# A change to a kernel

A Trainium2 kernel in raw Bass. Each change is traced through the code before it is run; then its result is given, and at the end why.

## The inputs

From the reference program:

~~~python
D_MODEL = 2048
BATCH = 1
SEQ = 256
DEPTH = 1
POOL_WIDTH = 1024
POOL_GROUPS = 4
POOL_WINDOWS = (2, 4, 8, 16)
POOL_GROUP_DIM = POOL_WIDTH // POOL_GROUPS
CONF_WIDTH = 1024
CONF_KERNEL = 31
SCONV_WIDTH = 1024
SCONV_KERNEL = 3
N_BRANCH = 3
OFF_POOL = POOL_WIDTH
OFF_CONF = OFF_POOL + 2 * CONF_WIDTH
OFF_SCONV = OFF_CONF + 3 * SCONV_WIDTH
D_IN = OFF_SCONV + N_BRANCH * D_MODEL
D_FF = 5504
FFN_KERNEL = 3
EPS = 1e-6
DEPTH_2 = 2
GRID_W = 64
CTX_LEN = 256
HD = 64
H_A = 8
D_A = H_A * HD
H_B = 12
HKV_B = 4
D_B = H_B * HD
KV_B = HKV_B * HD
H_C = 6
NOPE_C = 128
ROPE_DIM = 64
QK_C = NOPE_C + ROPE_DIM
V_C = 128
D_C = H_C * V_C
Q_LORA = 768
KV_LORA = 512
D_MIX = D_A + D_B + D_C
N_IN = 3 * D_A + D_B + 2 * KV_B + Q_LORA + KV_LORA + ROPE_DIM + D_MIX
NA_ROWS = 8
NA_COLS = 16
SW_WINDOW = 128
SW_BLOCK = 128
Q_BLOCK = 128
ROPE_BASE = 10000.0
ADA_SCALE = 0.5
NEG_INF = -1e30
_drawn_inputs = setup_inputs
def setup_inputs(seed=0):
    out = dict(first_inputs(seed))
    for name, value in second_inputs(seed + 1).items():
        if name != "x":
            out[name + "_2"] = value
    return out
def setup_inputs(seed=0):
    import zlib
    import numpy as np
    out = dict(_drawn_inputs(seed))
    spreads = {}
    factors = {'gate_b': 8.0,
     'pool_scale': 2.673,
     'conf_conv_b': 4.894,
     'conf_ln_g': 3.374,
     'conf_ln_b': 8.0,
     'ctx_2': 3.242,
     'norm_w_2': 8.0,
     'b_ada_2': 8.0,
     'qn_a_2': 8.0,
     'kn_a_2': 8.0,
     'rpb_a_2': 8.0,
     'qn_b_2': 8.0,
     'kn_b_2': 8.0,
     'sink_b_2': 8.0,
     'qa_norm_2': 8.0,
     'kva_norm_2': 8.0,
     'w_qb_2': 4.386,
     'qn_c_2': 8.0,
     'kn_c_2': 8.0}
    for name, (base, spread) in spreads.items():
        noise = np.random.default_rng([zlib.crc32(name.encode()), seed]).standard_normal(out[name].shape)
        drawn = base * np.exp(spread * noise) if base else spread * noise
        out[name] = __import__('jax').numpy.asarray(drawn.astype(out[name].dtype))
    for name, factor in factors.items():
        out[name] = (out[name] * factor).astype(out[name].dtype)
    return out
~~~

## The kernel

This version passes the check below. Parts that the changes do not touch are left out, as marked.

~~~python
from contextlib import ExitStack
import numpy as np
import concourse.bass as bass
from concourse import mybir
F32 = mybir.dt.float32
F32R = mybir.dt.float32r
ALU = mybir.AluOpType
ACT = mybir.ActivationFunctionType
AX_X = mybir.AxisListType.X
P = 128
D = 2048
S = 256
KD = D // P
# ... lines 14 to 16 left out
QW = 8 * P
# ... lines 18 to 21 left out
LATE = 3
# ... lines 23 to 32 left out
FF_CH = D_FF // P
FF_GROUP = 8
FF_GROUPS = FF_CH // FF_GROUP
FF_REST = FF_CH - FF_GROUPS * FF_GROUP
FF_K = 3
LAYERS = 2
HD = 64
H_A, H_B, HKV_B, H_C = 8, 12, 4, 6
QK_C = 192
NOPE = 128
Q_LORA, KV_LORA = 768, 512
SW_WINDOW = 128
GRID_W = 64
NA_ROWS, NA_COLS = 8, 16
NEG = -1e30
# ... lines 48 to 54 stand in the diff
    out, pos, cpos, a, n = [], 0, 0, 0, len(quarters)
    out = [dict(pre=[], mods=[], rows=[], fold=[], add=[]) for _ in range(n)]
    for t, (nq, m) in list(enumerate(zip(quarters, mods), 0)):
        if t == 0 and before:
            for _ in range(before):
                out[0]["pre"].append((pos, a))
                if a % 8 == 7:
                    for lag, what in zip(lags, ("rows", "fold", "add")):
                        out[min(lag, n - 1)][what].append(a // 8)
                pos, a = pos + 1, a + 1
        out[t].update(pos=pos, cpos=cpos, nq=nq)
        pos += nq
        cpos += nq
        for _ in range(m):
            out[t]["mods"].append((pos, a))
            if a % 8 == 7:
                for lag, what in zip(lags, ("rows", "fold", "add")):
                    out[min(t + 1 + lag, n - 1)][what].append(a // 8)
            pos, a = pos + 1, a + 1
    assert a % 8 == 0
    return out
FFN_WEAVE = [weave([2] * 2 * FF_GROUP + [1] * KD, m, lags=(0, 3, 4)) for m in MOD_GROUPS]
REST_WEAVE = weave([2] * 2 * FF_REST + [1] * KD, [0] * (2 * FF_REST + KD))
Z_SPLIT = [(2, 6, 8), (4, 5, 7)]
Z_BEFORE = 0
# ... lines 80 to 95 stand in the diff
          ("br_c", 48, 32), ("br_a", 48, 32), ("br_b", 48, 32), ("wo", 32, 16),
# ... lines 97 to 103 stand in the diff
_q = _t = 0
for _name, _nq, _nt in PHASES:
    Q0[_name], T0[_name] = _q, _t
    _q, _t = _q + _nq, _t + _nt
NQ = _q
def _banks():
    banks, free, last = [], [], {}
    for name, _, nt in PHASES:
        for t in range(nt):
            ts = len(banks)
            b = ts % 2 if name[:2] in ("za", "zb") else (ts + 2 * (name == "out0")) % BANKS
            if name == "mix" and t >= BANKS:
                b += BANKS
            banks.append(b)
            free.append(BANKS + last[b] + 1 if b in last else 1)
            last[b] = ts
# ... lines 120 to 122 left out
for _l in range(LAYERS):
    CHUNKS.update({Q0[f"kvb{_l}"] + _i: KV_LORA // P for _i in range(12)})
    CHUNKS.update({Q0[f"qb{_l}"] + _i: Q_LORA // P for _i in range(9)})
CHUNKS.update({Q0["ffn_rest"] + 4 * FF_REST + _i: FF_REST for _i in range(16)})
def _converted():
    of = []
    for name, nq, _ in PHASES:
        own = set()
        if name == "ffn":
            own = {FFN_AT[g] + pos for g in range(FF_GROUPS) for e in FFN_WEAVE[g] for pos, _ in e["mods"]}
# ... lines 133 to 140 stand in the diff
NC = len(SQ)
C0 = {name: next(c for c, s in enumerate(SQ) if s >= Q0[name]) for name, _, _ in PHASES}
FFN_C = 3 * KD
def used(s, d):
    return P * CHUNKS.get(s, 8) if isinstance(d, int) and d == 0 else QW
PARAMS = [("norm1_g", KD), ("norm2_g", KD), ("gate_b", 3 * KD), ("pool_scale", KB),
          ("conf_w", KB * CONF_K), ("conf_b", KB), ("ln_g", KB), ("ln_b", KB), ("sconv_w", KB * SCONV_K),
          ("ffn_w", FF_CH * 2 * FF_K), ("final_g", KD), ("norm_w", LAYERS * KD), ("b_ada", LAYERS * 3 * KD), ("cvec", KD * 2),
# ... lines 149 to 153 left out
for _name, _n in PARAMS:
    PO[_name] = _o
    _o += _n
# ... lines 157 to 160 left out
for _name, _n in CONSTS:
    CO[_name] = _o
    _o += _n
NCONST = _o
STAGES = ["centered", "third_cat", "acc_cat", "silu_c", "x_ffn"]
for _l in range(LAYERS):
    STAGES += [f"{_s}{_l}" for _s in ("gains", "a", "b", "c")] + ["out0"] * (_l == 0)
STAGES.remove("gains1")
STAGES.insert(STAGES.index("out0"), "gains1")
STAGE = {name: n + 1 for n, name in enumerate(STAGES)}
def repeat(eng, count, body, peel=0):
# ... lines 172 to 175 left out
    elif n == 1:
# ... lines 177 to 183 left out
def build(nc, stream, xT, ctxT, params, consts, natten, out):
# ... lines 185 to 187 left out
    at = {}
    top = [(nc.sbuf_base + 31) // 32 * 32]
    def region(name, size):
        at[name] = top[0]
        top[0] += (size + 31) // 32 * 32
        assert top[0] <= nc.sbuf_usable_end, (name, top[0], nc.sbuf_usable_end)
    def sb(name, shape, dt, where, off=0):
        return nc.alloc_sbuf_tensor_at(name, [P] + list(shape), dt, offset=at[where] + off)
    region("raw", SLOTS * QW * 4)
    region("whi", HI_SLOTS * QW * 4)
    region("x", KD * 2 * S * 4)
    region("hcat", KD * 4 * S * 4)
    region("q", 38 * KIB)
    region("consts", CO["invcount"] * 4)
    region("small", (96 * 2 + KD * 3 + 24 + LAYERS * H_B + S + 120) * 4)
    region("work", 16 * KIB)
    region("gate_mod", 3 * KD * 4)
    region("cs", KD * 32 * 4)
    region("crow", 2 * QW * 4 - KD * 32 * 4 - PO["final_g"] * 4 // 32 * 32)
    region("params", NPARAM * 4)
    region("halves_r", P * 4)
    raw = sb("raw", [SLOTS, QW], F32, "raw")
    wlo = sb("wlo", [SLOTS, QW], F32R, "raw")
    whi = sb("whi", [HI_SLOTS, QW], F32R, "whi")
    X = sb("X", [KD, 2 * S], F32, "x")
    hcat = sb("hcat", [KD, 4 * S], F32R, "hcat")
    thirdcat = sb("thirdcat", [KB, 2 * S], F32R, "q")
    glu = sb("glu", [KB, S], F32, "q", 16 * KIB)
    conv = sb("conv", [KB, S], F32, "q", 24 * KIB)
    qkv = sb("qkv", [12, 2 * S], F32, "q")
# ... lines 218 to 246 left out
    c_silu = sb("c_silu", [2, KD], F32, "gate_mod", 0)
    gate_half = sb("gate_half", [KD], F32, "gate_mod", 2 * KD * 4)
    gate0_half = sb("gate0_half", [2, C_CHUNKS], F32, "gate_mod", 2 * KD * 4)
# ... lines 250 to 272 left out
    def cv(name, a=0, b=None):
        n = dict(CONSTS)[name]
        return con[:, CO[name] + a:CO[name] + (n if b is None else b)]
    with ExitStack() as ctx:
# ... lines 277 to 331 left out
        gate0_mods = sem("gate0_mods")
# ... lines 333 to 379 left out
        def job(name, srcs, n, width, scale=(), cat=(), after=None, roped=False, eps=EPS, at_=None, pairs=None):
# ... lines 381 to 394 left out
        JOBS_OF = {}
# ... lines 396 to 399 left out
        def rst_of(j, p0=0, p1=P):
            w = jobs[j]["width"]
            if jobs[j]["at"]:
                return jobs[j]["at"][1][p0:p1]
            return cq_rst[p0:p1, 0:w] if jobs[j]["name"] == "cq" else rst[p0:p1, j % 2, 0:w]
        def sum_of(j):
            if jobs[j]["at"]:
                c = jobs[j]["at"][0]
                return psum[:, 7, c:c + S]
            return psum[:, 4 + j % 2, 0:jobs[j]["width"]]
# ... lines 410 to 412 left out
        def running(name, acc, c, dst, pairs=None, eps=EPS):
            job(name, [whole(acc)], D, S, eps=eps, at_=(c, dst), pairs=pairs)
        group("norm1", lambda: job("norm1", [whole(X[:, k, 0:S]) for k in range(KD)], D, S))
# ... lines 416 to 423 left out
        def layer_jobs(l):
# ... lines 425 to 427 left out
            def heads(base, count, pname, width, roped):
                for k in range(count):
                    ap = qkv[:, base + k, 0:width]
                    job(pname, [(ap, halves, 0, P)], HD, width, scale=[(ap, pv(pname, l), 0, P)], roped=roped)
# ... lines 432 to 439 left out
            def lora(name, base, count, pname, cat, first):
                w = chunks_w(l) if name == "cq" else 2 * S
                srcs = [whole(qkv[:, base + k, 0:w]) for k in range(count)]
                pieces = [(qkv[:, base + k, 0:w], [(0, w, pv(pname, count * l + k), None)], cat, first + k)
                          for k in range(count)]
                job(name, srcs, P * count, w, cat=pieces)
# ... lines 446 to 450 left out
        for l in range(LAYERS):
            for name, targets in ((f"b{l}", [qkv[:, k, 0:S] for k in range(8)]),
# ... lines 453 to 457 left out
        for l in range(LAYERS):
            for name, src, base, count in ((f"a{l}", qkv, 8, 4), (f"b{l}", qkv, 8, 2), (f"c{l}", qkv, 0, 6)):
                VTS_OF[name] = range(len(vts), len(vts) + count)
                vts += [(src[:, base + k, :], k * P) for k in range(count)]
        def projections(name, l):
            w = chunks_w(l)
            tiles_, items = [], {}
            def at_(u, *item):
                items.setdefault(u, []).append(item)
            def heads_at(js, tile0):
                for n, j in enumerate(js):
                    t = tile0 + n
                    lag = 3 if l and name == "a" else 2
                    at_(t + lag, "sum", j, 0, 1)
                    at_(t + lag, "fin", j)
                    if jobs[j]["roped"]:
                        at_(t + 3, "rope", ROPES_OF[f"{name}{l}"][n])
                    at_(t + 1, "sq", j, 0, 1, t)
                    at_(t + 1, "sqlo", j)
            if name in "ab":
# ... lines 478 to 484 stand in the diff
            else:
                for t in range(11):
                    tiles_.append((Q0[f"c{l}"] + (2 * t if l else C_WEAVE[t]["pos"]), 2, 8, hcat, 0, 2 * S if t < 5 else w, qkv, t + 6 if t < 5 else t - 5))
                for t in range(12):
                    tiles_.append((Q0[f"kvb{l}"] + t, 1, 4, ckvcat, 0, 2 * S, cqk if t < 6 else qkv, KN + t if t < 6 else t - 6))
                for t in range(9):
                    tiles_.append((Q0[f"qb{l}"] + t, 1, 6, hcat, 10, w, cqk, QROPE + t // 3 if t % 3 == 0 else 2 * (t // 3) + t % 3 - 1))
                k0, v0, q0_ = 11, 17, 23
                ckv, cq = JOBS_OF[f"ckv{l}"][0], JOBS_OF[f"cq{l}"][0]
                at_(4, "sq", ckv, 0, 4, 3)
                at_(5, "sum", ckv, 0, 4)
                at_(5, "fin", ckv)
                for m in range(5):
                    at_(6 + m, "cat", ckv, m)
                at_(9, "sq", cq, 0, 3, 7)
                at_(10, "sum", cq, 0, 3)
                at_(k0, "sq", cq, 3, 6, 10)
                at_(k0 + 1, "sum", cq, 3, 6)
                at_(k0 + 1, "fin", cq)
                at_(k0 + 1, "kpe")
                at_(k0 + 2, "rope", ROPES_OF[f"kpe{l}"][0])
                for m in range(7):
                    at_(k0 + 3 + m, "cat", cq, m)
                n0 = CSQS * l
                at_(k0, "csq", n0)
                at_(k0 + 2, "col", n0)
                for h in range(H_C):
                    at_(k0 + 1 + h, "csq", n0 + 1 + h)
                    at_(k0 + 2 + h, "col", n0 + 1 + h)
                for g in range(3):
                    at_(k0 + 3 + 2 * g, "kfin", g)
                    at_(k0 + 4 + 2 * g, "spread", g)
# ... lines 517 to 525 left out
            order = ("sum", "kpe", "fin", "rope", "vt", "cat", "col", "kfin", "spread", "qfin", "sq", "csq", "sqlo")
            for u in items:
                items[u].sort(key=lambda it: order.index(it[0]))
            steps = max(len(tiles_), max(items) + 1)
            return tiles_, [items.get(u, []) for u in range(steps)]
        CSQS = 16
        csqs = []
        for l in range(LAYERS):
            w_ = chunks_w(l)
            csqs.append(dict(l=l, src=qkv[:, 10, :], sel=halves[:, 0:1], col=24, width=2 * S, group=0, tile=4, psum=False))
            for h in range(H_C):
                csqs.append(dict(l=l, src=cqk[:, KN + h, :], sel=ones[:, 0:1], col=4 * (h % 2), width=2 * S, group=h // 2,
                                 tile=11 + h, psum=False))
            for i in range(9):
                t, m = i // 3, i % 3
                if m == 0:
                    csqs.append(dict(l=l, src=psum[:, BANK[T0[f"qb{l}"] + i], 0:w_], sel=halves[:, 0::HD],
                                     col=40, width=w_, group=3 + t, tile=23 + i, psum=True))
                else:
                    csqs.append(dict(l=l, src=cqk[:, 2 * t + m - 1, 0:w_], sel=ones[:, 0:1], col=32 + 4 * (m - 1), width=w_,
# ... lines 546 to 550 left out
        Y_PLACE = KD - Y_EARLY
# ... lines 552 to 556 left out
        def pair_of(l, kind, c, qt):
            q0 = P * qt
            ctx_q = qt >= 2
            k0, nk = (S, S) if ctx_q else (0, 2 * S)
            u = dict(no=len(pairs), kind=kind, c=c, nk=nk, k0=k0, q0=q0, bias=None, swa=None, sink=None,
# ... lines 562 to 591 left out
        def beside(kind, l):
            n, slots = len(PAIRS_OF[f"{kind}{l}"]), 4 * Z_SPLIT[l]["ab".index(kind) + 1]
            at = {2 + -(-p * (slots - 3) // (n + 1)): p for p in range(n + 2)}
# ... lines 595 to 611 left out
        def _(sp):
# ... lines 613 to 661 left out
        def _(act):
# ... lines 663 to 676 left out
            def squares(j, a, b):
                J = jobs[j]
                if J["name"] in SPLIT:
# ... lines 680 to 683 left out
                    act.activation(sq_hi[:, i + 1, 0:J["width"]], sq[:, i, 0:J["width"]], ACT.Copy).then_inc(sq_split, 1)
                    return
                for m in range(a, b):
                    ap, _, p0, p1 = J["srcs"][m]
# ... lines 688 to 691 left out
                    act.activation(sq[p0:p1, n % 4, 0:J["width"]], ap, ACT.Square).then_inc(sq_ready, 1)
# ... lines 693 to 696 left out
            def cat_hi_part(J, m):
                _, parts, cat, k = J["cat"][m]
# ... lines 699 to 706 left out
            def run_job(j):
                J = jobs[j]
# ... lines 709 to 714 left out
            def piece(n, nb, cat, k, c0):
                act.wait_ge(piece_ready, n + nb + 1)
                act.activation(pick(cat, k, c0, c0 + S), tmp[:, n % 2, 0:S], ACT.Copy).then_inc(piece_hi, 1)
# ... lines 718 to 774 left out
            for k in range(16):
                hi(C0["pool"] + k + AHEAD)
                if k % 2 == 1:
                    t = k // 2
                    act.wait_ge(weights_used, Q0["pool"] + k + SLOTS + 1)
# ... lines 780 to 799 left out
            for k in range(2):
                hi(C0["mix"] + k + AHEAD)
                act.wait_ge(weights_used, Q0["mix"] + k + SLOTS + 1)
# ... lines 803 to 850 left out
            def y_hi(l, g):
# ... lines 852 to 855 left out
                at = (a + Y_PLACE) % KD
                act.activation(hcat[:, at:at + b - a, 0:chunks_w(l)], X[:, a:b, 0:chunks_w(l)], ACT.Copy).then_inc(ycat_hi, 1)
# ... lines 858 to 873 left out
            def ffn(weave_, c0, cb, n, g=0, at_=None, wide=None):
                for t, e in enumerate(weave_):
                    if wide is not None and 0 < t <= 2 * n:
                        ts = T0["ffn"] + 32 * wide + t - 1
                        act.wait_ge(weights_used, SQ[c0 + weave_[t - 1]["cpos"] + 1] + SLOTS + 1)
                        act.wait_ge(psum_free, BANKS + ts - 1)
                        act.activation(tmp[:, (t - 1) % 2, S:2 * S], psum[:, BANK[ts], S:2 * S], ACT.Copy).then_inc(up_right, 1)
# ... lines 881 to 928 left out
            def projected(name, l):
                tiles_, items = projections(name, l)
# ... lines 931 to 939 left out
            def for_heads(todo, first, l):
                for it in sorted(todo, key=lambda it: it[0] not in ("sq", "csq")):
                    if it[0] == "fin":
                        root(it[1])
                    elif it[0] == "csq":
                        n, C = it[1], csqs[it[1]]
                        if n == CSQS * l:
                            ckv = jobs[JOBS_OF[f"ckv{l}"][0]]
                            act.wait_ge(cat_lo, ckv["cat0"] + len(ckv["cat"]))
# ... lines 949 to 954 left out
                        act.activation(csq[:, n % 4, 0:C["width"]], C["src"], ACT.Square).then_inc(csq_ready, 1)
# ... lines 956 to 991 left out
            def gate(l, z):
                name, t = Z_TILE[l][z]
                of_tile(ACT.Tanh, tmp, BANK[T0[name] + t], SQ[C0[name] + 2 * t + 1], 0, SIG[f"z{l}"] + z, 0,
                        width=chunks_w(l), scale=0.5)
            def z_beside(kind, l, carry):
                name, us = f"z{kind}{l}", PAIRS_OF[f"{kind}{l}"]
                at = beside(kind, l)
# ... lines 999 to 1013 left out
            for l in range(LAYERS):
# ... lines 1015 to 1020 left out
                for m in range(KD // 2):
                    pair(JOBS_OF[f"hx{l}"][0], m)
                    if l and m == 0:
                        act.wait_ge(x_tile, XT["out0"] + KD + 1)
                        act.wait_ge(rsq_used, RS["out0"] + KD + 1)
# ... lines 1026 to 1054 left out
                for t, e in enumerate(OUT_WEAVE):
                    for k in range(2 if t < KD - 1 else 1):
                        hi(C0["out0"] + 2 * t + k + AHEAD)
                    act.wait_ge(x_tile, XT["out0"] + t + 1)
                    act.wait_ge(rsq_used, RS["out0"] + t + 1)
# ... lines 1060 to 1064 left out
        def _(vec):
# ... lines 1066 to 1082 left out
            def cat_lo_part(J, m):
                ap, parts, cat, k = J["cat"][m]
# ... lines 1085 to 1093 left out
            def deviation(j):
                J = jobs[j]
# ... lines 1096 to 1110 left out
            def cat_chunk(j, m):
                J = jobs[j]
                if m < len(J["cat"]):
                    ap, parts, cat, k = J["cat"][m]
# ... lines 1115 to 1128 left out
            def pair(j, m, between=None):
                _, c = jobs[j]["pairs"]
# ... lines 1131 to 1355 left out
            def y_lo(l, g):
                a, b = YCAT[g]
                w, at = chunks_w(l), (a + Y_PLACE) % KD
                vec.wait_ge(ycat_hi, len(YCAT) * l + g + 1)
                vec.tensor_tensor(hcat[:, at:at + b - a, 2 * S:2 * S + w], X[:, a:b, 0:w],
                                  hcat[:, at:at + b - a, 0:w].bitcast(F32), ALU.subtract).then_inc(ycat_lo, 1)
            def mean_squares(l, g):
# ... lines 1363 to 1370 left out
                if g < 3:
                    own, other = psum[:, bank, 0:8], kpe_sum.unsqueeze(1).to_broadcast([P, 2, 4])
                else:
                    own, other = psum[:, bank, 32:40], psum[:, bank, 40:48].rearrange("p (h b) -> p h b", h=2)[:, :, 0:nb]
# ... lines 1375 to 1377 left out
                own = own.rearrange("p (h b) -> p h b", h=2)[:, :, 0:nb]
                vec.tensor_tensor(st, own, other, ALU.add).then_inc(col_used, 1)
# ... lines 1380 to 1441 left out
            def mod_rows(e, last, d):
                for b in e["rows"]:
# ... lines 1444 to 1456 left out
            def ffn(weave_, c0, q0, t0, cb, block0, n, g=0, at_=None, wide=None):
                for t, e in enumerate(weave_):
                    for k in range(e["nq"]):
                        lo(c0 + e["cpos"] + k + AHEAD)
                    if at_:
                        at_(t)
                    s = q0 + e["pos"] + e["nq"] - 1
# ... lines 1464 to 1492 left out
                    elif n < FF_GROUP or wide == FF_GROUPS - 2:
# ... lines 1494 to 1511 left out
                    pair(JOBS_OF["hc0"][0], m // 2)
            def last_extra(t):
                if t == 0:
                    pair(JOBS_OF["hc0"][0], KD // 2)
            ffn(REST_WEAVE, C0["ffn_rest"], Q0["ffn_rest"], T0["ffn_rest"], 0, 0, FF_REST, at_=rest_extra)
            for g in range(FF_GROUPS):
                ffn(FFN_WEAVE[g], C0["ffn"] + FFN_C * g, Q0["ffn"] + FFN_AT[g], T0["ffn"] + 32 * g,
# ... lines 1519 to 1527 stand in the diff
                    for c in range(2):
                        start = gate0_half[:, c, t:t + 1] if half_ else pv("b_ada", j)
                        total = ada_t[:, c, j:j + 1] if half_ else gate0_half[:, c, t:t + 1]
                        fence()
                        last = vec.tensor_tensor_reduce(psum[:, 6:8, :].rearrange("p b c -> p (b c)"), raw[:, s % SLOTS, :],
                                                        crow0[:, c, :], 1.0, start, ALU.mult, ALU.add, total)
                    last.then_inc(gate0_mods, 1)
            def square_low(j):
                w, i = jobs[j]["width"], 2 * (split_no(j) % 2)
                vec.wait_ge(sq_split, split_no(j) + 1)
                vec.tensor_tensor(sq_hi[:, i, 0:w], sq[:, i, 0:w], sq_hi[:, i + 1, 0:w].bitcast(F32),
                                  ALU.subtract).then_inc(sq_ready, 1)
            def projected(name, l):
                tiles_, items = projections(name, l)
# ... lines 1542 to 1549 stand in the diff
                    if nq == 2:
                        lo(SQ.index(s) + 1 + AHEAD)
                    w, dst, j = tiles_[u][5:8]
                    for it in items[u]:
                        if it[0] == "sqlo" and not low_by_pool(it[1]):
                            square_low(it[1])
                    tile_done(s + nq - 1, 0)
                    ps = psum[:, BANK[T0[f"{name}{l}"] + u], 0:w]
# ... lines 1558 to 1565 left out
                return items[len(tiles_):]
            def for_heads(todo, l, over=False):
                for it in todo:
                    if it[0] == "sqlo" and over and not low_by_pool(it[1]):
                        square_low(it[1])
                    elif it[0] == "fin":
# ... lines 1572 to 1574 left out
                    elif it[0] == "kpe":
                        vec.tensor_tensor(qk_weight, pv("kn_cn", l), pv("qn_cn", l), ALU.mult)
                        vec.tensor_scalar(cqk[:, KR, :], qkv[:, 10, :], pv("kn_cr", l), None, ALU.mult)
                        vec.drain().then_inc(rope_in, 1)
                    elif it[0] == "rope":
# ... lines 1580 to 1591 left out
                    elif it[0] == "cat":
                        cat_chunk(it[1], it[2])
                    elif it[0] in ("kfin", "qfin"):
                        mean_squares(l, it[1] + (3 if it[0] == "qfin" else 0))
                    elif it[0] == "spread":
                        scale_k(l, it[1])
            def maxima(no):
# ... lines 1599 to 1609 left out
                elif u["swa"] is not None:
# ... lines 1611 to 1616 left out
                if u["kind"] == "c":
                    qt = u["q0"] // P
                    vec.tensor_tensor(negmax, top_, q_minus[:, 2 * u["c"]:2 * u["c"] + 2, qt], ALU.mult).then_inc(max_ready, 1)
                elif u["sink"] is None:
# ... lines 1621 to 1652 left out
            def z_beside(kind, l, carry):
                name, us = f"z{kind}{l}", PAIRS_OF[f"{kind}{l}"]
                at = beside(kind, l)
# ... lines 1656 to 1680 left out
            for l in range(LAYERS):
# ... lines 1682 to 1686 left out
                    tile_done(Q0["out0"] + OUT_WEAVE[-1]["pos"] + 1, 0)
# ... lines 1688 to 1750 left out
                def row_products(e):
                    for pos, a in e["mods"]:
                        s, (t, half_) = Q0["out0"] + pos, divmod(a, 2)
                        j = 48 + 2 * KD + t
                        start = gate_half[:, t:t + 1] if half_ else pv("b_ada", j)
                        total = ada_t[:, 0, j:j + 1] if half_ else gate_half[:, t:t + 1]
                        vec.wait_ge(raw_in[s % SLOTS], 16 * (s // SLOTS + 1))
                        fence()
                        vec.tensor_tensor_reduce(row_product[:, a % 2, :], raw[:, s % SLOTS, :], crow[:, QW * half_:QW * half_ + QW],
                                                 1.0, start, ALU.mult, ALU.add, total).then_inc(gate_mods, 1)
                def out_tiles(i):
                    for k in range(8):
                        lo(C0["out1"] + k + AHEAD, 8 * i)
                        if k % 2 == 1:
                            out_tile(1, 4 * i + k // 2, BANK[T0["out1"] + k // 2], Q0["out1"] + k, 8 * i)
# ... lines 1766 to 1771 left out
                else:
                    gains(1)
                    vec.wait_ge(crow_in, 16)
                    for t, e in enumerate(OUT_WEAVE):
                        row_products(e)
                        if t:
                            lo(C0["out0"] + 2 * t + AHEAD - 1)
                        lo(C0["out0"] + 2 * t + AHEAD)
                        s = Q0["out0"] + e["pos"] + 1
                        out_tile(0, t, BANK[T0["out0"] + t], s, 0)
                        vec.drain().then_inc(x_tile, 1)
        @block.tensor
# ... lines 1784 to 1790 stand in the diff
                    pe.wait_ge(lo_ready, s + q + d + 1)
                    if ready:
                        ready(q)
                    for k in range(nch):
                        kk = (k0 + 8 * q + k) % KD
                        h, l_ = weight(s + q, P * k)
# ... lines 1797 to 1803 stand in the diff
                            last.then_inc(weights_used, 1 + (len(rows) if q == nq - 1 else 0))
                        if beside_ and k % 4 == 3:
                            beside_(2 * q + k // 4)
            def wide_tile(s, d, ts, td, c0, k0=0, ready=None):
                pe.wait_ge(psum_free, FREE[ts] + td)
                for q in range(2):
                    pe.wait_ge(lo_ready, s + q + d + 1)
                    if ready:
                        ready(q)
                    for k in range(8):
                        last = wide_chunk(s + q, BANK[ts], c0, k, (k0 + 8 * q + k) % KD, q == 0 and k == 0, q == 1 and k == 7)
                    last.then_inc(weights_used, 1)
            def wide_chunk(s, bank, c0, k, kk, first, last):
                h, l_ = weight(s, P * k)
                both = hcat[:, kk, :].rearrange("p (l t c) -> p t l c", l=2, t=2)[:, c0 // S, :, :]
                pe.matmul(psum[:, bank, :].rearrange("p (l c) -> p l c", l=2), h, both, start=first, stop=False)
                return pe.matmul(psum[:, bank, 0:S], l_, both[:, 0, :], start=False, stop=last)
            def tiles(name, count, step, cat, c0, loff, width, skip=0, k0=0, wide=False):
                def body(i, t0=0):
                    for t in range(t0, step):
                        if wide:
                            wide_tile(C0[name] + 2 * t, 2 * step * i, T0[name] + t, step * i, c0, k0=k0)
                            continue
                        tile(C0[name] + 2 * t, 2 * step * i, T0[name] + t, step * i, cat, c0, loff, width, k0=k0)
# ... lines 1828 to 1833 left out
            def mod_quarters(mods, q0, d):
                for m, (pos, a) in enumerate(mods):
                    s, q = q0 + pos, a % 8
                    if m % 2 == 0:
                        for s_ in (q0 + pos_ for pos_, _ in mods[m:m + 2]):
# ... lines 1839 to 1851 left out
            def first_two(name, ready):
                s, t, width = C0[name], T0[name], S
                pe.wait_ge(psum_free, FREE[t + 1])
                def one(tile_, kk):
                    h, l_ = weight(s + 2 * tile_ + kk // 8, P * (kk % 8))
                    dst = psum[:, (t + tile_) % BANKS, 0:width]
                    pe.matmul(dst, h, hcat[:, kk, 0:width], start=(kk == 0), stop=False)
                    pe.matmul(dst, h, hcat[:, kk, 2 * S:2 * S + width], start=False, stop=False)
                    return pe.matmul(dst, l_, hcat[:, kk, 0:width], start=False, stop=(kk == KD - 1))
                pe.wait_ge(lo_ready, s + 1)
                for k in range(0, KD, 2):
                    ready(k)
# ... lines 1864 to 1887 left out
            def sums(j, a, b):
                J = jobs[j]
# ... lines 1890 to 1901 left out
                for m in range(a, b):
                    _, sel, p0, p1 = J["srcs"][m]
# ... lines 1904 to 1910 left out
            def cat_ready(j):
                J = jobs[j]
                pe.wait_ge(cat_lo, J["cat0"] + len(J["cat"]))
# ... lines 1914 to 1927 left out
            tile(C0["conf"] + 2, 0, T0["conf"] + 1, 0, hcat, S, 2 * S, S,
                 beside_=lambda n: sums(JOBS_OF["norm1"][0], 4 * n, 4 * n + 4))
# ... lines 1930 to 1950 left out
            def branch(name, cat, c0, loff, k0):
                def body(i):
                    for t in range(8):
                        s, ts = C0[name] + 24 * i + 3 * t, T0[name] + 16 * i + 2 * t
# ... lines 1955 to 1972 left out
            wide_tile(C0["wo"], 0, T0["wo"], 0, S, ready=lambda q: pe.wait_ge(piece_lo, PIECE["acc"] + 8 * q + 8 + 2))
# ... lines 1974 to 1978 left out
            def down_tile(s, d, ts, td, nch):
                pe.wait_ge(psum_free, FREE[ts] + td)
                pe.wait_ge(lo_ready, s + d + 1)
                for kk in range(nch):
                    last = down_chunk(BANK[ts], s, kk, kk == 0, kk == nch - 1)
                last.then_inc(weights_used, 1)
            def late(q0, d, t0, td, nch, ready, halved):
                for first in (True, False):
                    if not first:
                        ready()
                    for t in range(LATE):
                        if first:
                            pe.wait_ge(psum_free, t0 + t + td + 1)
                        for kk in range(nch - 1) if first else (nch - 1,):
                            if first and kk == 0:
                                pe.wait_ge(lo_ready, q0 + t + d + 1)
                            if halved:
                                last = down_chunk((t0 + t) % BANKS, q0 + t, kk, kk == 0, not first)
                                continue
                            h, l_ = weight(q0 + t, P * kk)
# ... lines 1999 to 2004 left out
            def ffn(weave_, c0, q0, t0, cb, block0, n, g=0, at_=None, first=None, wide=False, group=None):
                def ready(k):
                    pe.wait_ge(piece_lo, FF_GROUP * g + (PIECE["ffn"] + cb + k + 2))
                dc, td = FFN_C * g, 32 * g
                halved = n == FF_GROUP and group != FF_GROUPS - 2
                for t, e in enumerate(weave_):
                    s = c0 + e["cpos"]
                    if t < 2 * n and wide:
                        wide_tile(s, dc, t0 + t, td, S)
                    elif t < 2 * n:
                        tile(s, dc, t0 + t, td, *HC, ready=first if t == 0 else None)
                    elif t == 2 * n:
                        ready(n - 1)
                        late(s, dc, t0 + t, td, n, lambda: ready(n), halved)
                    elif t >= 2 * n + LATE:
                        if halved:
                            down_tile(s, dc, t0 + t, td, n)
                        else:
                            tile(s, dc, t0 + t, td, thirdcat, 0, S, S, nq=1, nch=n)
                    mod_fold(e, block0)
                    mod_quarters(e["mods"], q0, 0)
# ... lines 2026 to 2028 left out
            ffn(REST_WEAVE, C0["ffn_rest"], Q0["ffn_rest"], T0["ffn_rest"], 0, 0, FF_REST, at_=JOBS_OF["norm2"][0],
                first=lambda q: pe.wait_ge(norm2_lo, 8 * q + 8))
            for g_ in range(FF_GROUPS):
                if g_ == 1:
                    pe.wait_ge(h2_lo, KD)
                ffn(FFN_WEAVE[g_], C0["ffn"] + FFN_C * g_, Q0["ffn"] + FFN_AT[g_], T0["ffn"] + 32 * g_,
                    FF_REST + FF_GROUP * g_, FFN_BLOCK[g_], FF_GROUP,
                    at_=JOBS_OF["hc0"][0] if g_ == FF_GROUPS - 2 else None, wide=0 < g_ < FF_GROUPS - 1, group=g_)
            def projected(name, l):
                tiles_, items = projections(name, l)
                first = T0[f"{name}{l}"]
                for u, (s, nq, nch, cat, k0, w) in enumerate(t[0:6] for t in tiles_):
                    if u == 1 and PAIRS_OF[f"{name}{l}"][0]:
                        pe.wait_ge(o_used, PAIRS_OF[f"{name}{l}"][0])
                    for_heads(items[u], first, l)
                    ready = None
                    if name == "a" and l and u == 4:
                        ready = lambda q: pe.wait_ge(h_lo, jobs[JOBS_OF["hc1"][0]]["pair0"] + 4 * q + 4 + 2)
                    if name == "c" and u == 11:
                        cat_ready(JOBS_OF[f"ckv{l}"][0])
# ... lines 2049 to 2056 stand in the diff
                    if it[0] == "sum":
                        sums(it[1], it[2], it[3])
                    elif it[0] == "col":
                        n, C = it[1], csqs[it[1]]
                        g = 6 * l + C["group"]
                        pe.wait_ge(csq_ready, n + 1)
                        if n == CSQS * l:
                            pe.wait_ge(stat_ready, JOBS_OF[f"cq{l}"][0] + 1)
                        if C["group"] >= 2:
                            pe.wait_ge(col_used, g - 1)
                        for b in range(C["width"] // P):
# ... lines 2068 to 2071 left out
                    elif it[0] == "spread":
# ... lines 2073 to 2084 left out
                    elif it[0] == "rope":
# ... lines 2086 to 2092 left out
                    elif it[0] == "vt":
# ... lines 2094 to 2121 left out
            def values(no):
# ... lines 2123 to 2127 left out
                for c, h in [(c, h) for c in range(n) for h in range(2)] if nv == HD else \
                        [(c, h) for h in range(2) for c in range(n)]:
                    v = vtok[:, u["k0"] // P + c, u["v"][h]:u["v"][h] + nv]
# ... lines 2131 to 2140 left out
            def z_beside(kind, l, carry):
                name, us = f"z{kind}{l}", PAIRS_OF[f"{kind}{l}"]
                at = beside(kind, l)
# ... lines 2144 to 2151 left out
                for t in range(Z_SPLIT[l]["ab".index(kind) + 1]):
                    tile(C0[name] + 2 * t, 0, T0[name] + t, 0, hcat, 0, 2 * S, chunks_w(l),
                         beside_=lambda h: slot(4 * t + h))
            def token_sums(j):
                J = jobs[j]
                pe.wait_ge(stat_ready, j)
                pe.wait_ge(sq_ready, J["src0"] + 1)
                pe.wait_ge(rsq_ready, RS["out0"] + KD)
# ... lines 2160 to 2170 left out
            def last_out0(c, quarters=(0, 1), between=None):
                s, bank = C0["out0"] + OUT_WEAVE[-1]["cpos"], 5 if c else BANK[T0["out0"] + KD - 1]
                if not c:
                    pe.wait_ge(psum_free, FREE[T0["out0"] + KD - 1])
# ... lines 2175 to 2188 left out
            def out_chunks(l, t, a, b, rows=()):
                s, ts, w = C0[f"out{l}"] + 2 * t, T0[f"out{l}"] + t, chunks_w(l)
                dst = psum[:, BANK[ts], 0:w]
                if a == 0:
                    pe.wait_ge(psum_free, FREE[ts])
                for kk in range(a, b):
                    if kk in (a, 8):
                        pe.wait_ge(lo_ready, s + kk // 8 + 1)
                    if kk in [first for first, _ in YCAT]:
                        pe.wait_ge(ycat_lo, len(YCAT) * l + sum(first <= kk for first, _ in YCAT))
                    if rows and kk == KD - 1:
                        pe.wait_ge(gate_mods, rows[-1][1] + 1)
# ... lines 2201 to 2210 left out
                    if kk % 8 == 7:
                        last.then_inc(weights_used, 1 + (len(rows) if kk == KD - 1 else 0))
            for l in range(LAYERS):
# ... lines 2214 to 2262 left out
                for t, e in enumerate(OUT_WEAVE):
                    if t < 2:
                        out_chunks(l, t, Y_EARLY, KD, rows=e["mods"])
                    elif t < KD - 1:
                        tile(C0["out0"] + e["cpos"], 0, T0["out0"] + t, 0, hcat, 0, 2 * S, w, k0=Y_PLACE,
                             rows=e["mods"], rows_made=gate_mods)
# ... lines 2269 to 2271 left out
        def _(pool):
            def piece(n, nb, cat, k, c0, loff):
                pool.wait_ge(piece_hi, n + nb + 1)
                pool.tensor_tensor(pick(cat, k, c0 + loff, c0 + loff + S), tmp[:, n % 2, 0:S],
                                   pick(cat, k, c0, c0 + S).bitcast(F32), ALU.subtract).then_inc(piece_lo, 1)
# ... lines 2277 to 2355 left out
            pool.wait_ge(weights_used, Q0["wo"] + 31 + SLOTS + 1)
# ... lines 2357 to 2380 left out
            def square_low(j):
                w, i = jobs[j]["width"], 2 * (split_no(j) % 2)
# ... lines 2383 to 2385 left out
            for l in range(LAYERS):
                r = resid.rearrange("p (k t) -> p k t", k=KD)[:, :, 0:S]
                pool.wait_ge(vector_stage, STAGE["out0" if l else "x_ffn"])
# ... lines 2389 to 2398 left out
                if l == 0:
                    pool.wait_ge(gate0_mods, C_CHUNKS)
                    crow0_load(1)
                    pool.wait_ge(vt_used, VTS_OF["c0"][-1] + 1)
# ... lines 2403 to 2408 left out
                if l == 0:
                    pool.memset(racc[:, 0, :], 0.0)
                    pool.drain()
                    for k in range(KD - 1):
                        add_square(RS["out0"] + k, k % 2, 0, racc[:, 0, :])
                    pool.drain().then_inc(sq_ready, 1)
                    add_square(RS["out0"] + KD, KD % 2, 0, racc[:, 0, S:2 * S])
                    pool.drain().then_inc(sq_ready, 1)
def _quarters(w):
    k, m = w.shape
    kp = -(-k // (8 * P)) * 8 * P
    if kp != k:
        w = np.concatenate([w, np.zeros((kp - k, m), w.dtype)])
    return w.reshape(kp // (8 * P), 8, P, m // P, P).transpose(3, 0, 2, 1, 4).reshape(m // P, kp // (8 * P), P, QW)
def _stream(w):
    w_in = _quarters(w["w_in"][0])
    parts = []
    def put(a):
        parts.append(a.reshape(-1, P, QW))
    put(w_in[[KB + c + 8 * g for c in range(8) for g in range(2)]])
    put(w_in[0:8])
    put(w_in[[24 + c + o for c in range(8) for o in (8, 16, 0)]])
    put(w["pool_w"][0].reshape(2, 2, 2, P, 2, P).transpose(0, 3, 1, 4, 2, 5))
    for proj, g in (("sconv_proj", 2), ("pool_proj", 0), ("conf_proj", 1)):
        put(np.concatenate([w_in[48 + 16 * g:64 + 16 * g], _quarters(w[proj][0])], axis=1))
    put(_quarters(w["w_o"][0]))
    up = _quarters(w["ffn_up"][0])
    ada = w["w_ada_2"].reshape(LAYERS, 8, 2, P, 12, 512).transpose(0, 4, 1, 3, 2, 5).reshape(-1, P, QW)
    ada = ada.reshape(-1, 8, P, QW)[BLOCKS].reshape(-1, P, QW)
    rows = w["w_ada_2"][:, :, 2 * D:].reshape(LAYERS, KD, P, KD, P).transpose(0, 3, 4, 2, 1).reshape(LAYERS, KD, P, 2, QW)
    rows_c = rows[0, KD - C_CHUNKS:].transpose(2, 0, 1, 3).reshape(-1, P, QW)
    rows_out = rows[1].transpose(0, 2, 1, 3).reshape(-1, P, QW)
    def put_woven(weave_, tiles_, mods):
        for e, t in zip(weave_, tiles_):
            put(t)
            for _, a_ in e["mods"]:
                put(mods[a_])
    for g in range(-1, FF_GROUPS):
        b = FF_REST + FF_GROUP * (g + 1)
        a = 0 if g < 0 else FF_REST + FF_GROUP * g
        weave_ = FFN_WEAVE[g] if g >= 0 else REST_WEAVE
        tiles_ = [up[c + FF_CH * v] for c in range(a, b) for v in range(2)] + list(_quarters(w["ffn_down"][0][P * a:P * b]))
        put_woven(weave_, tiles_, ada[8 * FFN_BLOCK[max(g, 0)]:])
    for l in range(LAYERS):
        u = w["w_in_2"][l]
        qa, ka, va, qb, kb, vb, cq, ckv, kpe, z = np.split(
            u, [512, 1024, 1536, 2304, 2560, 2816, 3584, 4096, 4160], axis=1)
# ... lines 2456 to 2462 stand in the diff
        cw = _quarters(np.concatenate([ckv, kpe, kpe, cq], axis=1))
# ... lines 2464 to 2470 stand in the diff
        put(_quarters(np.concatenate([part for t in range(0, H_C, 2) for part in (
            q[:, t:t + 2, NOPE:].reshape(Q_LORA, -1), q[:, t, :NOPE], q[:, t + 1, :NOPE])], axis=1)))
        o = w["w_out_2"][l]
        oq = _quarters(np.concatenate([o[:512], _heads(o[512:1280], 0), o[1280:]], axis=0))
        if l:
            put(oq)
        else:
            put_woven(OUT_WEAVE, oq, rows_out)
    return np.concatenate(parts)
def _heads(a, axis):
    a = np.moveaxis(a, axis, 0)
    a = a.reshape(H_B, HD, -1)[B_ORDER].reshape(H_B * HD, -1)
    return np.moveaxis(a, 0, axis)
# ... lines 2484 to 2486 left out
def _params(w):
    twice = lambda a: np.concatenate([a, a], axis=1)
# ... lines 2489 to 2504 left out
    return np.ascontiguousarray(np.concatenate([f[n] for n, _ in PARAMS], axis=1))
def _consts():
# ... lines 2507 to 2519 left out
    ang = np.concatenate([ar, ar, ac, ac] * 2, axis=1).T.astype(np.float64)
# ... lines 2521 to 2523 left out
    swa = np.concatenate([swa[:P, P:], swa[P:, :P]], axis=1)
# ... lines 2525 to 2527 left out
    return np.concatenate([f[n] for n, _ in CONSTS], axis=1).astype(np.float32)
# ... lines 2529 to 2559 left out
~~~

## The check

Each version is built for the chip and then run in the instruction-level simulator with its race detector on. The run must end, and the outputs must be finite and agree with the reference within bounds. A version can fail by a data race, a semaphore race, a deadlock, NaN or inf, wrong values, a read of memory that it has not written, or a refusal by the build. The simulator fills memory that was never written with NaN and refuses most reads of bytes that still belong to an earlier tile.

## Change 1, to the kernel above

~~~diff
--- before.py
+++ after.py
@@ -48,7 +48,7 @@
 B_ORDER = [3 * (2 * t + a) + i for t in range(2) for i in range(3) for a in range(2)]
 ADA_BLOCKS = LAYERS * 3 * D // 512
 MOD_FFN = [0, 2, 2, 0, 2, 2, 2, 0, 2, 2, 0, 2, 2, 2, 0, 2] + [0] * LATE + [2, 0] * 5 + [0] * 3
-MOD_FEW = [0, 2, 0, 0, 2, 0, 0, 2, 0, 0, 2, 0, 0, 2, 0, 0] + [0] * LATE + [2, 0, 0, 2, 0, 0, 2] + [0] * 6
+MOD_FEW = [0, 0, 0, 2, 0, 0, 0, 2, 0, 0, 0, 2, 0, 0, 0, 2] + [0] * KD
 MOD_GROUPS = [MOD_FEW if g == 0 else MOD_FFN for g in range(FF_GROUPS)]
 assert all(len(m) == 2 * FF_GROUP + KD for m in MOD_GROUPS)
 def weave(quarters, mods, before=0, lags=(0, 1, 2)):
@@ -80,16 +80,19 @@
 Z_FRONT = [[], [4, 5, 6]]
 Z_CONV = [[[4], [5, 6]], [[], [], [7, 8], [9, 10]]]
 Z_PAIRS = 4
+MOD_A = [0] + [1] * 8 + [0] * 3
 MOD_C = [1, 1, 2, 1, 2, 1, 2, 1, 2, 1, 2]
+A_WEAVE = weave([2] * 12, MOD_A)
 C_WEAVE = weave([2] * 11, MOD_C)
-C_CHUNKS = sum(MOD_C) // 2
+A_ROWS = sum(MOD_A)
+C_CHUNKS = (A_ROWS + sum(MOD_C)) // 2
 MOD_OUT = [0] + [2, 2, 3, 2, 2, 3, 2, 2, 3, 2, 2, 3, 2, 2] + [0]
 Z_WEAVE = [weave([2] * Z_SPLIT[0][0], [0] * KD), weave([2] * Z_SPLIT[1][0], [0] * KD, Z_BEFORE)]
 OUT_WEAVE = weave([2] * KD, MOD_OUT)
 Z_MODS = [0, Z_BEFORE]
 FFN_BLOCK = [sum(map(sum, MOD_GROUPS[:g])) // 8 for g in range(FF_GROUPS)]
 FFN_AT = [3 * KD * g + 8 * FFN_BLOCK[g] for g in range(FF_GROUPS)]
-C_BLOCK = 3 * D // 512 - sum(MOD_C) // 8
+C_BLOCK = 3 * D // 512 - 2 * C_CHUNKS // 8
 BLOCKS = [*range(C_BLOCK), *range(3 * D // 512, 5 * D // 512)]
 assert 8 * len(BLOCKS) == sum(map(sum, MOD_GROUPS)) and sum(MOD_OUT) == 2 * KD and not Z_BEFORE
 PHASES = [("conf", 32, 16), ("pool", 16, 8), ("sconv", 48, 24), ("mix", 2, 8),
@@ -97,7 +100,7 @@
           ("ffn_rest", 4 * FF_REST + 16, 2 * FF_REST + 16), ("ffn", 3 * KD * FF_GROUPS + 8 * len(BLOCKS), 32 * FF_GROUPS)]
 for _l in range(LAYERS):
     _n = Z_SPLIT[_l]
-    PHASES += [(f"z{_l}", 2 * _n[0] + Z_MODS[_l], _n[0]), (f"a{_l}", 24, 12), (f"za{_l}", 2 * _n[1], _n[1]),
+    PHASES += [(f"z{_l}", 2 * _n[0] + Z_MODS[_l], _n[0]), (f"a{_l}", 24 + (0 if _l else A_ROWS), 12), (f"za{_l}", 2 * _n[1], _n[1]),
                (f"b{_l}", 20, 10), (f"zb{_l}", 2 * _n[2], _n[2]), (f"c{_l}", 22 + (0 if _l else sum(MOD_C)), 11), (f"kvb{_l}", 12, 12),
                (f"qb{_l}", 9, 9), (f"out{_l}", 32 + (0 if _l else sum(MOD_OUT)), 16)]
 Q0, T0 = {}, {}
@@ -133,8 +136,8 @@
         elif name in ("z0", "z1"):
             l = int(name[1])
             own = {pos for e in Z_WEAVE[l] for pos, _ in e["pre"] + e["mods"]}
-        elif name in ("c0", "out0"):
-            own = {pos for e in (C_WEAVE if name == "c0" else OUT_WEAVE) for pos, _ in e["mods"]}
+        elif name in ("a0", "c0", "out0"):
+            own = {pos for e in dict(a0=A_WEAVE, c0=C_WEAVE, out0=OUT_WEAVE)[name] for pos, _ in e["mods"]}
         of += [Q0[name] + k for k in range(nq) if k not in own]
     return of
 SQ = _converted()
@@ -478,7 +481,8 @@
                 nt = 12 if name == "a" else 10
                 nq_, nv_ = (4, 4) if name == "a" else (6, 2)
                 for t in range(nt):
-                    tiles_.append((Q0[f"{name}{l}"] + 2 * t, 2, 8, hcat, 0, w if t < nq_ else 2 * S, qkv, t))
+                    at = A_WEAVE[t]["pos"] if name == "a" and l == 0 else 2 * t
+                    tiles_.append((Q0[f"{name}{l}"] + at, 2, 8, hcat, 0, w if t < nq_ else 2 * S, qkv, t))
                 heads_at(JOBS_OF[f"{name}{l}"], 0)
                 for n, v in enumerate(VTS_OF[f"{name}{l}"]):
                     at_(nt - nv_ + n + 2, "vt", v, nt - nv_ + n)
@@ -1519,9 +1523,9 @@
                     FF_REST + FF_GROUP * g, FFN_BLOCK[g], FF_GROUP, at_={FF_GROUPS - 2: ctx_extra, FF_GROUPS - 1: last_extra}.get(g),
                     wide=g if 0 < g < FF_GROUPS - 1 else None)
             stage("x_ffn")
-            def gate0_products(e):
+            def gate0_products(q0, e, first):
                 for pos, a in e["mods"]:
-                    s, (half_, t) = Q0["c0"] + pos, divmod(a, C_CHUNKS)
+                    s, (half_, t) = q0 + pos, divmod(first + a, C_CHUNKS)
                     j = 4 * C_BLOCK + t
                     vec.wait_ge(crow0_in, 16 * (half_ + 1))
                     vec.wait_ge(raw_in[s % SLOTS], 16 * (s // SLOTS + 1))
@@ -1542,8 +1546,10 @@
                 for u, (s, nq) in enumerate(t[0:2] for t in tiles_):
                     if name == "a" and l and Z_PAIRS + u <= KD // 2:
                         pair(JOBS_OF["hc1"][0], Z_PAIRS + u)
+                    if name == "a" and l == 0:
+                        gate0_products(Q0["a0"], A_WEAVE[u], 0)
                     if name == "c" and l == 0 and u < len(C_WEAVE):
-                        gate0_products(C_WEAVE[u])
+                        gate0_products(Q0["c0"], C_WEAVE[u], A_ROWS)
                     if u < len(tiles_) - 1 or name != "c":
                         lo(SQ.index(s) + AHEAD)
                     for_heads(items[u], l)
@@ -1784,7 +1790,7 @@
         def _(pe):
             def weight(c, col, n=P):
                 return whi[:, c % HI_SLOTS, col:col + n], wlo[:, SQ[c] % SLOTS, col:col + n]
-            def tile(s, d, ts, td, cat, c0, loff, width, nq=2, nch=8, k0=0, ready=None, beside_=None, rows=(), rows_made=None):
+            def tile(s, d, ts, td, cat, c0, loff, width, nq=2, nch=8, k0=0, ready=None, beside_=None, rows=(), rows_made=None, made=0):
                 pe.wait_ge(psum_free, FREE[ts] + td)
                 dst = psum[:, BANK[ts], 0:width]
                 for q in range(nq):
@@ -1797,7 +1803,7 @@
                         pe.matmul(dst, h, cat[:, kk, c0:c0 + width], start=(q == 0 and k == 0), stop=False)
                         pe.matmul(dst, h, cat[:, kk, c0 + loff:c0 + loff + width], start=False, stop=False)
                         if rows and q == nq - 1 and k == nch - 1:
-                            pe.wait_ge(rows_made, rows[-1][1] + 1)
+                            pe.wait_ge(rows_made, made + rows[-1][1] + 1)
                         last = pe.matmul(dst, l_, cat[:, kk, c0:c0 + width], start=False,
                                          stop=(q == nq - 1 and k == nch - 1))
                         if k == nch - 1:
@@ -2049,8 +2055,10 @@
                     if name == "c" and u == 23:
                         cat_ready(JOBS_OF[f"cq{l}"][0])
                     rows = C_WEAVE[u]["mods"] if name == "c" and l == 0 and u < len(C_WEAVE) else ()
+                    if name == "a" and l == 0:
+                        rows = A_WEAVE[u]["mods"]
                     tile(SQ.index(s), 0, first + u, 0, cat, 0, 2 * S, w, nq=nq, nch=nch, k0=k0, ready=ready,
-                         rows=rows, rows_made=gate0_mods)
+                         rows=rows, rows_made=gate0_mods, made=A_ROWS if name == "c" else 0)
                 return items[len(tiles_):]
             def for_heads(todo, first, l):
                 for it in todo:
@@ -2456,7 +2464,11 @@
         zq = _quarters(np.concatenate([z[:, :512], _heads(z[:, 512:1280], 1), z[:, 1280:]], axis=1))
         na, nb = Z_SPLIT[l][0], sum(Z_SPLIT[l][:2])
         put_woven(Z_WEAVE[l], zq[:na], ())
-        put(_quarters(np.concatenate([qa, ka, va], axis=1)))
+        aw = _quarters(np.concatenate([qa, ka, va], axis=1))
+        if l:
+            put(aw)
+        else:
+            put_woven(A_WEAVE, aw, rows_c)
         put(zq[na:nb])
         put(_quarters(np.concatenate([_heads(qb, 1), kb, vb], axis=1)))
         put(zq[nb:])
@@ -2464,7 +2476,7 @@
         if l:
             put(cw)
         else:
-            put_woven(C_WEAVE, cw, rows_c)
+            put_woven(C_WEAVE, cw, rows_c[A_ROWS:])
         kv = w["w_kvb_2"][l].reshape(KV_LORA, H_C, 2, P)
         put(_quarters(kv.transpose(0, 2, 1, 3).reshape(KV_LORA, -1)))
         q = w["w_qb_2"][l].reshape(Q_LORA, H_C, QK_C)
~~~

### Trace

1. The diff, hunk by hunk.
 - `MOD_FEW`: fewer modulation quarters in ffn group 0.
 - `MOD_A`, `A_WEAVE`, `A_ROWS`: gate rows woven into a0. `C_CHUNKS` and `C_BLOCK` change, and with them `BLOCKS`.
 - `PHASES`: a0 gets `A_ROWS` more quarters.
 - `_converted`: those quarters are kept out of `SQ`.
 - `projections`: a0 tile positions come from `A_WEAVE`.
 - `gate0_products(q0, e, first)`: row index `first + a`; it touches raw slots, `crow0`, `gate0_half`, `ada_t`, PSUM banks 6 and 7, and `gate0_mods`.
 - Vector `projected`: products are called in a0 too.
 - PE `tile`: `made` offsets the wait on `rows_made`; `projected` passes rows for a0.
 - `_stream`: `rows_c` is split between a0 and c0.

2. Counts. The old `MOD_FEW` sums to 10 + 6 = 16; the new one to 4*2 = 8, with length 16 + 16 = 32. `MOD_FFN` sums to 22 + 10 = 32. The groups sum to 8 + 4*32 = 136. `sum(MOD_C)` = 16 and `A_ROWS` = 8, so `C_CHUNKS` = 24//2 = 12 and `C_BLOCK` = 12 - 24//8 = 9. `BLOCKS` holds 9 + 8 = 17 entries, and 8*17 = 136. Both asserts hold. In `weave`, group 0 ends with a = 8, the fold schedule is rows at 16, fold at 19, add at 20, and `a % 8 == 0` holds. `A_WEAVE` also ends at 8.

3. Does the data match the index? `rows[0, KD - C_CHUNKS:]` takes gate chunks 4 to 15. The transpose makes it half-major, so row r is (half r//12, chunk r%12). a0 has r = 0..7: half 0, t = 0..7. c0 has r = 8..23: r = 8 is (0, 8), r = 12 is (1, 0), r = 23 is (1, 11). `divmod(first + a, C_CHUNKS)` gives the same pairs. `j = 4 * C_BLOCK + t` is 36..47, which are chunks 4..15 of the gate third (32..47). The stream slice `rows_c[A_ROWS:]` gives c0 rows 8..23. The indices agree.

4. Positions. `A_WEAVE[0]` has pos 0, nq 2, no mod. t = 1: pos 2, mod at 4. t = 4: pos 11, mod at 13. t = 8: pos 23, mod at 25. t = 11: pos 32, so 34 quarters in total, but `PHASES` has 24 + 8 = 32. Correction of the run: each mod tile takes 3, so t = 1 is at 2, t = 2 at 5, t = 4 at 11, t = 8 at 23, t = 9 at 26, t = 10 at 28, t = 11 at 30, and the end is 32. This equals `PHASES`. The own set {4, 7, ..., 25} is left out of `SQ`, and `SQ.index(s)` finds each first tile quarter.

5. Semaphores. At a0 u = 1 Vector waits for the raw slot, does two reductions and raises `gate0_mods` to 1. PE at tile 1 waits 0 + 0 + 1 = 1, and its last matmul adds 1 + 1 to `weights_used`. At u = 8 the wait is 8. In c0 `made` is 8: tile 0 has a = 0 and waits 9; the last tile has a = 15 and waits 24. The Vector product of each u stands before its `lo` and `tile_done`, so PE's wait does not depend on a later Vector step. Pool waits `gate0_mods` for 12, which are exactly the twelve half-0 rows, before `crow0_load(1)`; row 12 waits `crow0_in` 32. No cycle appears among the printed lines. The place of `crow0_load(0)` is left out, and a0 now needs it earlier than c0 did.

6. PSUM. The dummy output of each product is `psum[:, 6:8, :]`. Does another a0 user hold those banks at u = 1..8? Value transposes start at u = nt - nv_ + 2 = 10, after PE has waited for `gate0_mods` 8 in tile 8. The banks of rope and of the transposes are in omitted lines. That stays open.

7. Does every buffer sized by `C_CHUNKS` still fit? `gate0_half = sb("gate0_half", [2, C_CHUNKS], F32, "gate_mod", 2 * KD * 4)` starts at byte 128 of a region of `3 * KD * 4` = 192 bytes. Before, 2*8*4 = 64 bytes ended it at 192 exactly. Now 2*12*4 = 96 bytes end it at 224. `sb` compares nothing with the region size, and 192 is a multiple of 32, so the last 32 bytes are the first 32 bytes of region `cs`. Entry (c, t) lies at 128 + 4*(12c + t): c = 1, t = 4 is at 192 and t = 11 at 220. So `gate0_half[1, 4..11]` is eight floats at the head of `cs`.

8. What lives there at that time? The region `crow` is sized `2 * QW * 4 - KD * 32 * 4 - PO["final_g"] * 4 // 32 * 32`, so an 8192-byte row buffer starting at `cs` runs over `cs`, `crow` and the parameters before `final_g`. `crow0` is indexed `crow0[:, c, :]` against a raw row of 1024 floats, which is also 8192 bytes for two c. Its declaration is left out; the layout and its lifetime (after `x_ffn`, before `crow`) point to the same bytes, by inference.

9. Consequence under that placement. In a0, row 4 (half 0, t = 4) writes `total` for c = 1 to byte 192, which is `crow0[0, 0]`. Row 5 then multiplies a partial gate sum as if it were the first activation, and rows 5 to 11 see up to seven bad elements. After 12 increments `crow0_load(1)` overwrites all eight stored half sums, so at rows 16 to 23 `start` for c = 1 is an activation value. The bias and half of a 2048-term sum are lost for eight chunks of 128 gate values, and the head of the new c = 0 row is overwritten again from row 24 on, which does not exist; in half 1 the total goes to `ada_t`, so no further damage follows.

10. Is this a race rather than wrong values? The writes and the c = 0 reads are all Vector instructions with `fence()` before each. The DMA follows Pool's wait on `gate0_mods`, and the half-1 products wait for `crow0_in`. Each access is ordered, every value is finite, and the bytes have been written, so no NaN arises.

11. Weighing. Row indices, stream, tile counts and `made` are consistent. The overrun of `gate0_half` by 32 bytes into `cs` is certain; that `crow0` lies there rests on the region arithmetic. Lesser risks are banks 6 and 7 in a0 and an early enough first load of `crow0`. The forecast is a run that ends with wrong gate values of the second block's first layer.

Verdict before the run: it gives wrong values (chance of passing: 17 in 100).

### Result

The version read memory that it had not written, or went out of bounds.

~~~text
RuntimeError: Attempt to read data for sbuf tensor crow0_85 (id: 42) accessed memory that's potentially conflicting with
  - gate0_half_88 (line 198, 
~~~

## Trying a fix

Step 7 found it: `gate0_half` ends at byte 224 of the 192-byte `gate_mod`. The message names `crow0_85` as the tensor read and `gate0_half_88` as the conflict, so steps 8 and 9 place them rightly; 42 is the id of `crow0`, and line 198 belongs to the cut entry.

~~~diff
--- before.py
+++ after.py
@@ -250,5 +250,4 @@
     c_silu = sb("c_silu", [2, KD], F32, "gate_mod", 0)
     gate_half = sb("gate_half", [KD], F32, "gate_mod", 2 * KD * 4)
-    gate0_half = sb("gate0_half", [2, C_CHUNKS], F32, "gate_mod", 2 * KD * 4)
     ln_sum = sb("ln_sum", [2, S], F32, "q", 20 * KIB)
     up = sb("up", [S], F32, "work", 6 * KIB)
@@ -1531,6 +1530,6 @@
                     vec.wait_ge(raw_in[s % SLOTS], 16 * (s // SLOTS + 1))
                     for c in range(2):
-                        start = gate0_half[:, c, t:t + 1] if half_ else pv("b_ada", j)
-                        total = ada_t[:, c, j:j + 1] if half_ else gate0_half[:, c, t:t + 1]
+                        total = ada_t[:, c, j:j + 1]
+                        start = total if half_ else pv("b_ada", j)
                         fence()
                         last = vec.tensor_tensor_reduce(psum[:, 6:8, :].rearrange("p b c -> p (b c)"), raw[:, s % SLOTS, :],
~~~

Each half-0 sum now waits in its own final `ada_t` entry, so no product writes into the row buffer and no region grows. `fence()` stands between the write and the half-1 read. The second product reads its start and writes its total at one address, and entries 36 to 43 are filled already in a0; a left-out early reader of them would be a new fault. Banks 6 and 7 in a0 remain the other risk, but success is likelier than not. Chance of passing: 77 in 100.

The patched version passed the check.

The run confirms that the refused read is gone and that no left-out line needs the name `gate0_half`; it reported no fault in the in-place sums, nor in banks 6 and 7. The patched version was not run on a chip. "place them rightly" goes further than the message, which shows shared bytes but no start of `crow0`. The patch cures the fault and gives up no overlap and no part of the change. `sb` still compares no size with its region.

## Why change 1 failed

The deciding rule comes from the check: most reads of bytes that still belong to an earlier tile are refused, here one of bytes last written through `gate0_half` and read through `crow0`. `sb` enforces no region size; before the change an exact fit protected these lines, 128 + 2 * 8 * 4 = 192. A chip would be harmed too, by the code: half sums replace activations in later products, and `crow0_load(1)` likely overwrites stored half sums (not run).

The trace in hindsight. Steps 7 to 9 found the real cause, with the right bytes for `gate0_half`; the start of `crow0` remains an inference. Step 10 stopped short. It says "Each access is ordered, every value is finite, and the bytes have been written", and tested for a race and for NaN, but not for the rule that the simulator "refuses most reads of bytes that still belong to an earlier tile". `gate0_half` and `crow0` are separate allocations, so a write through one followed by a read through the other is stopped before any output is compared. Step 9 already had the likely pair: row 4 writes byte 192 and row 5 reads `crow0[:, 0, :]`.

Step 11 repeats the error by forecasting a run that ends. A smaller slip: step 4 first counts 34 quarters before correcting itself to 32. Step 6 left PSUM banks 6 and 7 open. The patched version uses them in the same way, and the check reported nothing there.

To carry over. When a change raises a constant that sizes a tensor placed at a fixed offset, add offset and bytes against the region size. If it runs into a live neighbour under another name, expect this simulator to refuse the read before wrong values can be compared.
